# A change to a kernel

A Trainium2 kernel in Tile for eight cores. Each change is traced through the code before it is run; then its result is given, and at the end why.

## The inputs

From the reference program:

~~~python
D_MODEL = 1024
BATCH = 1
SEQ = 1024
DEPTH = 1
MIX_WIDTH = D_MODEL
POOL_CH = D_MODEL // 4
POOL_GROUPS = 4
POOL_GROUP_DIM = POOL_CH // POOL_GROUPS
POOL_WINDOWS = (2, 4, 8, 16)
CONV_CH = D_MODEL // 4
DW_CONV_LEN = 31
MEM_TOKENS = 256
MEM_HEADS = 4
MEM_CH = D_MODEL // 2
MEM_HEAD_DIM = MEM_CH // MEM_HEADS
IN_PROJ_WIDTH = POOL_CH + 2 * CONV_CH + MEM_CH
N_EXPERTS = 64
TOP_K = 8
EXPERT_DIM = D_MODEL // 4
SHARED_DIM = D_MODEL // 4
ROUTED_SCALE = 2.5
MOE_BLOCK = 128
LN_EPS = 1e-5
DEEPNORM_ALPHA = float((2 * DEPTH) ** 0.25)
DEEPNORM_BETA = float((8 * DEPTH) ** -0.25)
kernel_name = "hymba_pool_conformer_memattn_moe_deepnorm"
_drawn_inputs = setup_float32
def setup_float32(seed: int = 0) -> dict:
    key = jax.random.key(0)
    ks = jax.random.split(key, 26)
    f32 = jnp.float32
    nrm = lambda k, shape, scale: jax.random.normal(k, shape, f32) * scale
    L = DEPTH
    return {
        "x": nrm(ks[0], (BATCH, SEQ, D_MODEL), 1.0),
        "mem": nrm(ks[1], (BATCH, MEM_TOKENS, D_MODEL), 1.0),
        "w_in": nrm(ks[2], (L, D_MODEL, IN_PROJ_WIDTH), D_MODEL ** -0.5),
        "w_pool": nrm(ks[3], (L, POOL_GROUPS, POOL_GROUP_DIM, POOL_GROUP_DIM), POOL_GROUP_DIM ** -0.5),
        "pool_scale": 1.0 + nrm(ks[4], (L, POOL_CH), 0.02),
        "w_dw": nrm(ks[5], (L, DW_CONV_LEN, CONV_CH), DW_CONV_LEN ** -0.5),
        "b_dw": nrm(ks[6], (L, CONV_CH), 0.02),
        "conv_norm_g": 1.0 + nrm(ks[7], (L, CONV_CH), 0.02),
        "conv_norm_b": nrm(ks[8], (L, CONV_CH), 0.02),
        "w_kv": nrm(ks[9], (L, D_MODEL, 2 * MEM_CH), D_MODEL ** -0.5),
        "w_out": nrm(ks[10], (L, MIX_WIDTH, D_MODEL), MIX_WIDTH ** -0.5 * DEEPNORM_BETA),
        "ln1_g": 1.0 + nrm(ks[11], (L, D_MODEL), 0.02),
        "ln1_b": nrm(ks[12], (L, D_MODEL), 0.02),
        "w_router": nrm(ks[13], (L, D_MODEL, N_EXPERTS), D_MODEL ** -0.5),
        "router_bias": nrm(ks[14], (L, N_EXPERTS), 0.01),
        "w_gate": nrm(ks[15], (L, N_EXPERTS, D_MODEL, EXPERT_DIM), D_MODEL ** -0.5),
        "w_up": nrm(ks[16], (L, N_EXPERTS, D_MODEL, EXPERT_DIM), D_MODEL ** -0.5),
        "w_down": nrm(ks[17], (L, N_EXPERTS, EXPERT_DIM, D_MODEL), EXPERT_DIM ** -0.5 * DEEPNORM_BETA),
        "w_gate_sh": nrm(ks[18], (L, D_MODEL, SHARED_DIM), D_MODEL ** -0.5),
        "w_up_sh": nrm(ks[19], (L, D_MODEL, SHARED_DIM), D_MODEL ** -0.5),
        "w_down_sh": nrm(ks[20], (L, SHARED_DIM, D_MODEL), SHARED_DIM ** -0.5 * DEEPNORM_BETA),
        "ln2_g": 1.0 + nrm(ks[21], (L, D_MODEL), 0.02),
        "ln2_b": nrm(ks[22], (L, D_MODEL), 0.02),
        "mem_norm_g": 1.0 + nrm(ks[23], (D_MODEL,), 0.02),
        "mem_norm_b": nrm(ks[24], (D_MODEL,), 0.02),
    }
def setup_float32(seed=0):
    import zlib
    import numpy as np
    out = dict(_drawn_inputs(seed))
    spreads = {}
    factors = {'pool_scale': 10.256,
     'b_dw': 3.132,
     'conv_norm_g': 12.042,
     'conv_norm_b': 11.91,
     'ln2_g': 20.662,
     'ln2_b': 21.341,
     'mem_norm_g': 8.0,
     'mem_norm_b': 10.68}
    for name, (base, spread) in spreads.items():
        noise = np.random.default_rng([zlib.crc32(name.encode()), seed]).standard_normal(out[name].shape)
        drawn = base * np.exp(spread * noise) if base else spread * noise
        out[name] = __import__('jax').numpy.asarray(drawn.astype(out[name].dtype))
    for name, factor in factors.items():
        out[name] = (out[name] * factor).astype(out[name].dtype)
    return out
def setup_inputs():
    return {k: jnp.asarray(v).astype(jnp.bfloat16) for k, v in setup_float32(0).items()}
~~~

## The kernel

This version passes the check below. Parts that the changes do not touch are left out, as marked.

~~~python
import numpy as np
import ml_dtypes
import concourse.bass as bass
from concourse import mybir
F32 = mybir.dt.float32
F16 = mybir.dt.float16
BF = mybir.dt.bfloat16
U32 = mybir.dt.uint32
I32 = mybir.dt.int32
ALU = mybir.AluOpType
ACTF = mybir.ActivationFunctionType
AX = mybir.AxisListType
ALL8 = ("core_a", "core_b", "hbm")
# ... lines 14 to 35 stand in the diff
        t0 = 128 * c
        for g, w in enumerate((2, 4, 8, 16)):
            lo = w // 2
            hi = w - 1 - lo
            for t in range(128):
                a, b = max(t0 + t - lo, 0), min(t0 + t + hi + 1, 1024)
                for s in range(a, b):
                    v = 1.0 / (b - a) - (1.0 if s == t0 + t else 0.0)
                    r = s - t0
                    if 0 <= r < 128:
                        p16[c, r, g * 128 + t] = v
                    elif r < 0:
                        p16[c, r + 16, 512 + g * 128 + t] = v
                    else:
                        p16[c, r - 128 + 16, 512 + g * 128 + t] = v
        for j in range(8):
            p16[c, 8 * c + j, 1024 + j] = 1.0
        p32[c, 0:16, 0] = 0.0 if c == 0 else 1.0
# ... lines 54 to 60 stand in the diff
    return c16, p16, p32, cbf
def kernel(tc, ins, outs):
    nc = tc.nc
    x, mem = ins["x"], ins["mem"]
    out = outs[0]
    V, S, G, T, SP = nc.vector, nc.scalar, nc.gpsimd, nc.tensor, nc.sync
    c16n, p16n, p32n, cbfn = _consts()
    c16d = nc.inline_tensor(c16n)
# ... lines 69 to 71 left out
    pid = SP.partition_id()
    from contextlib import ExitStack
    with ExitStack() as es:
        dram = es.enter_context(tc.tile_pool(name="dram", bufs=1, space=bass.MemoryType.DRAM))
        cp = es.enter_context(tc.sbuf_pool(name="cp", bufs=1))
        wp = es.enter_context(tc.sbuf_pool(name="wp", bufs=1))
        pt = es.enter_context(tc.psum_pool(name="pt", bufs=2))
        pm = es.enter_context(tc.psum_pool(name="pm", bufs=3))
        pa = es.enter_context(tc.psum_pool(name="pa", bufs=3))
        def PT(shape, dt=F16):
            return pt.tile(shape, dt, name="t", tag="t")
        def PM(shape, dt=F32):
            return pm.tile(shape, dt, name="m", tag="m")
# ... lines 85 to 91 stand in the diff
        p32 = cp.tile([128, 16], F32, name="p32")
        x1 = cp.tile([128, 1024], F16, name="x1")
        zero = cp.tile([128, 1024], BF, name="zero")
        pw = cp.tile([128, 4], F32, name="pw")
        wg_e = wp.tile([128, 6, 8, 512], BF, name="wg_e")
        wd_e = wp.tile([128, 6, 2, 1024], BF, name="wd_e")
        wg_s = wp.tile([128, 8, 512], BF, name="wg_s")
        wd_s = wp.tile([128, 2, 1024], BF, name="wd_s")
        hTs = cp.tile([128, 2, 128], F16, name="hTs")
# ... lines 101 to 107 stand in the diff
        V.memset(pw[:], -0.5)
        def rstd_of(dst, var_ap, n):
            G.tensor_tensor(dst, var_ap, pw[:, 0:n], ALU.pow)
# ... lines 111 to 118 stand in the diff
            m1 = mstk.enter_context(tc.sbuf_pool(name="m1", bufs=1))
            mem_sb = m1.tile([128, 2, 1024], BF, name="mem_sb")
            wkv = m1.tile([128, 8, 128], BF, name="wkv")
            x_sb = ap.tile([128, 1024], BF, name="x_sb")
            xh = ap.tile([32, 1024], BF, name="xh")
            wout = ap.tile([128, 8, 1024], BF, name="wout")
            wdw = ap.tile([31, 256], BF, name="wdw")
            bdw = ap.tile([1, 256], BF, name="bdw")
            cng = ap.tile([128, 256], BF, name="cng")
            cnb = ap.tile([128, 256], BF, name="cnb")
            wpl = ap.tile([128, 2, 128], BF, name="wpl")
            ln1g = ap.tile([128, 1024], BF, name="ln1g")
            ln1b = ap.tile([128, 1024], BF, name="ln1b")
# ... lines 132 to 187 stand in the diff
            for q in range(2):
                ps = PT([128, 4, 256], BF)
# ... lines 190 to 202 stand in the diff
            for k in range(8):
                T.matmul(st[:, 0:256], onesbf, memT[:, k, :], start=(k == 0), stop=(k == 7))
            for k in range(8):
                T.matmul(st[:, 256:512], onesbf, sq[:, k, :], start=(k == 0), stop=(k == 7))
            cb = PM([128, 2])
            for k in range(8):
                T.matmul(cb[:, 0:1], gwh[:, k, :], onesbf[:, 0:1], start=(k == 0), stop=False)
# ... lines 210 to 237 stand in the diff
                inc = cc.remote_dma_broadcast_einops(kvg[:], kvs[:], remote_sem=cc.sems[0], repeat="R p f -> S p R f")
                cc.wait_inc(cc.sems[0], inc, acquire=[kvg[:]])
            mstk.close()
            astk = ExitStack()
            a2 = astk.enter_context(tc.sbuf_pool(name="a2", bufs=1, reuse_waits="tile"))
            xT = ap.tile([128, 8, 160], BF, name="xT")
            xhT = ap.tile([128, 8, 32], BF, name="xhT")
            V.tensor_scalar(xh[:], xh[:], p32[0:32, 0:1], None, ALU.mult)
# ... lines 246 to 252 stand in the diff
            V.tensor_copy(xT[:, :, 0:16], ps[:, :, 0:16])
            V.tensor_copy(xT[:, :, 144:160], ps[:, :, 16:32])
            S.copy(xhT[:], ps[:])
            wps = PT([128, 2, 32], BF)
            for ct in range(2):
                T.transpose(wps[:, ct, 0:31], wdw[:, ct * 128:(ct + 1) * 128], ibf[0:31, 0:31])
            wdT = ap.tile([128, 2, 32], F32, name="wdT")
# ... lines 260 to 266 stand in the diff
                vg = PM([128, 160])
                for k in range(8):
                    T.matmul(vg[:], win[:, k, 512 + ct * 128:640 + ct * 128], xT[:, k, :], start=(k == 0), stop=(k == 7))
                for k in range(8):
                    T.matmul(va[:], win[:, k, 256 + ct * 128:384 + ct * 128], xT[:, k, :], start=(k == 0), stop=(k == 7))
                th = ap.tile([128, 160], F32, name="th", tag="th", bufs=2)
                S.activation(th[:], vg[:], ACTF.Tanh, scale=0.5)
                V.scalar_tensor_tensor(glu[:, ct, :], th[:], 1.0, va[:], ALU.add, ALU.mult)
            cv = PA([128, 256])
            for ct in range(2):
# ... lines 277 to 280 left out
            mxT = ap.tile([128, 8, 128], F16, name="mxT")
            def ln_stats(src_list, name):
                st6 = ap.tile([128, len(src_list), 6], F32, name="st6" + name)
                mv = ap.tile([128, 4], F32, name="mv" + name)
# ... lines 285 to 290 left out
            mv = ln_stats([cv[:]], "c")
# ... lines 292 to 298 left out
            ps = PT([128, 2, 128])
# ... lines 300 to 304 left out
            up = PM([128, 256])
# ... lines 306 to 312 left out
            dps = PM([128, 4, 128])
            for g in range(4):
                c0 = (g // 2) * 128
                T.matmul(dps[:, g, :], uo[:, c0:c0 + 128], p16[:, g * 128:(g + 1) * 128], start=True, stop=False)
                T.matmul(dps[:, g, :], uh[:, c0:c0 + 128], p16[0:32, 512 + g * 128:640 + g * 128], start=False, stop=True)
            dT = ap.tile([128, 2, 128], F16, name="dT")
            for g in range(4):
                r0 = 64 * (g % 2)
                S.copy(dT[r0:r0 + 64, g // 2, :], dps[r0:r0 + 64, g, :])
            yp = PM([128, 2, 128])
# ... lines 323 to 329 stand in the diff
                    T.matmul(qps[:, h, :], win[:, k, 768 + h * 128:896 + h * 128], xT[:, k, 16:144], start=(k == 0), stop=(k == 7))
            qh = ap.tile([128, 4, 128], F16, name="qh")
            ql = ap.tile([128, 4, 128], F16, name="ql")
            S.copy(qh[:], qps[:])
            V.tensor_tensor(ql[:], qps[:], qh[:], ALU.subtract)
            vsb = a2.tile([128, 4, 2, 128], F16, name="vsb")
            ps = PT([128, 8, 128])
            for h in range(4):
# ... lines 338 to 341 left out
            nm = ap.tile([128, 4], F32, name="nm")
# ... lines 343 to 347 left out
            for hp in range(2):
# ... lines 349 to 361 left out
                for hh in range(2):
                    h = 2 * hp + hh
                    V.tensor_scalar(pn[:, h, :], pe[:, h, :], rden[:, h:h + 1], None, ALU.mult)
                ps = PT([128, 4, 128])
                for hh in range(2):
                    for t in range(2):
                        T.transpose(ps[:, 2 * hh + t, :], pn[:, 2 * hp + hh, 128 * t:128 * t + 128], ident)
                V.tensor_copy(pTs[:, 2 * hp:2 * hp + 2], ps[:].rearrange("p (h t) d -> p h t d", h=2))
            ops = PM([128, 4, 128])
            for h in range(4):
# ... lines 372 to 377 stand in the diff
                for c in range(8):
                    T.matmul(mp[:], mxT[:, c, :], wout[:, c, n * 512:(n + 1) * 512], start=(c == 0), stop=(c == 7))
# ... lines 380 to 386 stand in the diff
                x1T = a2.tile([128, 8, 128], F16, name="x1T")
# ... lines 388 to 394 stand in the diff
                rt = a2.tile([128, 6, 64], F32, name="rt")
                rs_ = a2.tile([128, 12], F32, name="rs_")
                gt = a2.tile([128, 64], F16, name="gt")
                S.activation(rt[:, 0, :], lg[:], ACTF.Tanh, scale=0.5)
                V.tensor_scalar(rt[:, 1, :], rt[:, 0, :], 0.5, 0.5, ALU.mult, ALU.add)
                V.tensor_tensor(rt[:, 2, :], rt[:, 1, :], rb[:], ALU.add)
                V.max(rs_[:, 0:8], rt[:, 2, :])
                V.match_replace(rt[:, 3, :], rs_[:, 0:8], rt[:, 2, :], -1e30)
                V.tensor_tensor(rt[:, 4, :], rt[:, 2, :], rt[:, 3, :], ALU.not_equal)
# ... lines 404 to 409 stand in the diff
                V.tensor_copy(gTs[:], ps[:])
                inc2 = cc.remote_dma_broadcast_einops(gTa[:], gTs[:], remote_sem=cc.sems[1], repeat="R e t -> S e R t")
                cc.wait_inc(cc.sems[1], inc2, acquire=[gTa[:]])
                cc.wait_inc(cc.sems[0], inc1, acquire=[xall[:]])
            gu = PM([128, 512])
            for k in range(8):
                T.matmul(gu[:], x1T[:, k, :], wg_s[:, k, :], start=(k == 0), stop=(k == 7))
            sg = a2.tile([128, 256], F32, name="sg")
            hs = a2.tile([128, 256], F16, name="hs")
            S.activation(sg[:], gu[:, 0:256], ACTF.Silu)
            V.tensor_tensor(hs[:], sg[:], gu[:, 256:512], ALU.mult)
            ps = PT([128, 2, 128])
            for t in range(2):
                T.transpose(ps[:, t, :], hs[:, t * 128:(t + 1) * 128], ident)
            V.tensor_copy(hTs[:], ps[:])
            astk.close()
# ... lines 426 to 535 stand in the diff
                V.tensor_copy(cnt[:, 2:3], stp[:])
                dj = bp.tile([64, NX], F32, name="dj")
                aj = bp.tile([64, NX], F32, name="aj")
                b1 = bp.tile([64, NX], F16, name="b1")
                V.tensor_scalar(dj[:], p32[0:64, 1:1 + NX], cnt[:, 2:3], None, ALU.subtract)
# ... lines 541 to 586 stand in the diff
                inc = cc.remote_dma_broadcast_einops(rec[:], part[0:1024, :], remote_sem=cc.sems[0], rearrange="R (S p) f -> S p R f")
                cc.wait_inc(cc.sems[0], inc, acquire=[rec[:]])
            r2 = fp.tile([128, 1024], F32, name="r2")
            for n in range(2):
                f = PA([128, 512])
                for t in range(2):
                    T.matmul(f[:], hTs[:, t, :], wd_s[:, t, n * 512:(n + 1) * 512], start=(t == 0), stop=False)
                for r in range(8):
                    T.matmul(f[:], ibf, rec[:, r, n * 512:(n + 1) * 512], start=False, stop=(r == 7))
                V.scalar_tensor_tensor(r2[:, n * 512:(n + 1) * 512], x1[:, n * 512:(n + 1) * 512], ALPHA, f[:], ALU.mult, ALU.add)
            st6 = fp.tile([128, 2, 6], F32, name="st6f")
            mv = fp.tile([128, 4], F32, name="mvf")
# ... lines 599 to 607 left out
            with tc.collective(replica_groups=GROUPS, shared_outs=[oall[:]], sems=1) as cc:
                inc = cc.remote_dma_broadcast_einops(oall[:], ob[:], remote_sem=cc.sems[0], repeat="R p f -> S p R f")
                cc.wait_inc(cc.sems[0], inc, acquire=[oall[:]])
            SP.dma_start(out=out[0].rearrange("(r p) f -> p r f", p=128), in_=oall[:])
~~~

## The check

Each version is built for the chip and then run in the instruction-level simulator with its race detector on. The run must end, and the outputs must be finite and agree with the reference within bounds. A version can fail by a data race, a semaphore race, a deadlock, NaN or inf, wrong values, a read of memory that it has not written, or a refusal by the build. The simulator fills memory that was never written with NaN and refuses most reads of bytes that still belong to an earlier tile. Tile gives a tile its slot at its first write; tiles of one tag take their slots in the order in which the code first writes them, while other ready work may be reordered; a deadlock over slots is found when the kernel is built.

## Change 1, to the kernel above

~~~diff
--- before.py
+++ after.py
@@ -14,22 +14,21 @@
 GROUPS = [list(range(8))]
 ALPHA = float(2 ** 0.25)
 EPS = 1e-5
-CAP = 192
-HC = 96
-NX = 6
+CAP = 128
+NX = 8
 NP = 8 + NX
 def input_shard_spec():
     return {"w_kv": (None, None, ALL8)}
 def _consts():
     c16 = np.zeros((128, 544), np.float16)
     c16[:, 0:128] = np.eye(128)
-    c16[:, 128:320] = np.arange(CAP)[None, :] + 1
+    c16[:, 128:256] = np.arange(CAP)[None, :] + 1
     c16[:, 320:448] = CAP
     c16[0:64, 448:512] = np.triu(np.ones((64, 64)), 1)
     c16[0:64, 512] = np.arange(64)
     c16[:, 513] = 1.0
     c16[:, 520:528] = np.arange(8)[None, :] * 128 + np.arange(128)[:, None] + 1
-    c16[:, 528:533] = (np.arange(5)[None, :] + 1) * CAP
+    c16[:, 528:535] = (np.arange(7)[None, :] + 1) * CAP
     p16 = np.zeros((8, 128, 1032), np.float16)
     p32 = np.zeros((8, 128, 16), np.float32)
     for c in range(8):
@@ -54,7 +53,6 @@
         p32[c, 16:32, 0] = 0.0 if c == 7 else 1.0
         p32[c, :, 1:9] = 8 * np.arange(8)[None, :] + c
         p32[c, :, 9] = 1024 + np.arange(128) + 1
-        p32[c, :, 10] = 1024 + HC + np.arange(128) + 1
     cbf = np.zeros((128, 256), ml_dtypes.bfloat16)
     cbf[:, 0:128] = np.eye(128)
     cbf[:, 128:256] = 1.0
@@ -85,7 +83,7 @@
         def PA(shape, dt=F32):
             return pa.tile(shape, dt, name="a", tag="a")
         xall = dram.tile([1024, 1024], F16, name="xall")
-        part = dram.tile([1216, 1024], BF, name="part")
+        part = dram.tile([1152, 1024], BF, name="part")
         c16 = cp.tile([128, 544], F16, name="c16")
         cbf = cp.tile([128, 256], BF, name="cbf")
         p16 = cp.tile([128, 1032], F16, name="p16")
@@ -101,7 +99,7 @@
         ln2g = cp.tile([128, 1024], BF, name="ln2g")
         ln2b = cp.tile([128, 1024], BF, name="ln2b")
         ident = c16[:, 0:128]
-        iota1 = c16[:, 128:320]
+        iota1 = c16[:, 128:256]
         ibf = cbf[:, 0:128]
         onesbf = cbf[:, 128:256]
         V.memset(zero[:], 0.0)
@@ -111,8 +109,8 @@
         with tc.sbuf_pool(name="ap", bufs=1) as ap:
             win = ap.tile([128, 8, 1280], BF, name="win")
             diag = ap.tile([128, 2, 31, 128], BF, name="diag")
-            vecs = ap.tile([32, 128], BF, name="vecs")
-            vT = ap.tile([128, 32], BF, name="vT")
+            vecs = ap.tile([2, 128], BF, name="vecs")
+            vT = ap.tile([128, 2], BF, name="vT")
             kvg = ap.tile([128, 8, 512], F16, name="kvg")
             kvs = ap.tile([128, 512], F16, name="kvs")
             mstk = ExitStack()
@@ -132,56 +130,74 @@
             wr = ap.tile([128, 8, 64], BF, name="wr")
             rb = ap.tile([128, 64], BF, name="rb")
             V.memset(vecs[:], 0.0)
+            rows = wg_e[0:1, 5, :, :].rearrange("p k c -> p (k c)").rearrange("p (i f) -> p i f", i=4)
+            gbm = ap.tile([128, 2, 8], BF, name="gbm")
             V.memset(wpl[:], 0.0)
+            wgd = ins["w_gate"][0].rearrange("e (k p) c -> p e k c", p=128)
+            wud = ins["w_up"][0].rearrange("e (k p) c -> p e k c", p=128)
+            wdd = ins["w_down"][0].rearrange("e (k p) c -> p e k c", p=128)
+            thr = SP.alloc_register("thr")
+            landed = []
+            def paced(out_, in_, probe):
+                if len(landed) >= 3:
+                    SP.reg_load(thr, landed[-3])
+                SP.dma_start(out=out_, in_=in_)
+                landed.append(probe.bitcast(I32))
+            def load_expert(ev, wgt, wdt):
+                paced(wgt[:, :, 0:256], wgd[:, bass.ds(ev, 1), :, :].rearrange("p o k c -> p (o k) c"), wgt[0:1, 0, 0:2])
+                paced(wgt[:, :, 256:512], wud[:, bass.ds(ev, 1), :, :].rearrange("p o k c -> p (o k) c"), wgt[0:1, 0, 256:258])
+                paced(wdt, wdd[:, bass.ds(ev, 1), :, :].rearrange("p o k c -> p (o k) c"), wdt[0:1, 0, 0:2])
+            def zeros(i):
+                n = 2 if i < 4 else 1
+                SP.dma_start(out=part[256 * i:256 * i + 128 * n, :].rearrange("(a p) f -> p a f", p=128),
+                             in_=zero[:].unsqueeze(1).to_broadcast([128, n, 1024]))
+            win_v = ins["w_in"][0].rearrange("(k p) c -> p k c", p=128)
+            wout_v = ins["w_out"][0].rearrange("(k p) c -> p k c", p=128)
+            sp_order = ExitStack()
+            sp_order.enter_context(tc.manual_schedule(engines={mybir.EngineType.SP}))
+            SP.dma_start(out=mem_sb[:], in_=mem[0].rearrange("(t p) d -> p t d", p=128))
             SP.dma_start(out=cbf[:], in_=cbfd[:, :])
-            SP.dma_start(out=mem_sb[:], in_=mem[0].rearrange("(t p) d -> p t d", p=128))
-            SP.dma_start(out=vecs[0:8, :], in_=ins["mem_norm_g"][:].rearrange("(k p) -> k p", p=128))
-            SP.dma_start(out=vecs[8:16, :], in_=ins["mem_norm_b"][:].rearrange("(k p) -> k p", p=128))
-            SP.dma_start(out=vecs[16:18, :], in_=ins["pool_scale"][0].rearrange("(k p) -> k p", p=128))
-            SP.dma_start(out=wkv[:], in_=ins["w_kv"][0].rearrange("(k p) c -> p k c", p=128))
+            SP.dma_start(out=wkv[:], in_=ins["w_kv"][0].rearrange("(p k) c -> p k c", k=8))
+            SP.dma_start(out=gbm[:, 0, :], in_=ins["mem_norm_g"][:].rearrange("(p k) -> p k", k=8))
+            SP.dma_start(out=gbm[:, 1, :], in_=ins["mem_norm_b"][:].rearrange("(p k) -> p k", k=8))
             SP.dma_start(out=wdw[:], in_=ins["w_dw"][0])
             SP.dma_start(out=x_sb[:], in_=x[0, bass.ds(pid * 128, 128), :])
             SP.dma_start(out=xh[0:16, :], in_=x[0, bass.ds((pid * 128 + 1008) % 1024, 16), :])
             SP.dma_start(out=xh[16:32, :], in_=x[0, bass.ds((pid * 128 + 128) % 1024, 16), :])
             SP.dma_start(out=p32[:], in_=p32d[bass.ds(pid, 1), :, :].rearrange("o p f -> p (o f)"))
+            paced(win[:, :, 256:768], win_v[:, :, 256:768], win[0:1, 0, 256:258])
+            SP.dma_start(out=vecs[:], in_=ins["pool_scale"][0].rearrange("(k p) -> k p", p=128))
+            paced(win[:, :, 768:1280], win_v[:, :, 768:1280], win[0:1, 0, 768:770])
             SP.dma_start(out=c16[:], in_=c16d[:, :])
-            win_v = ins["w_in"][0].rearrange("(k p) c -> p k c", p=128)
-            SP.dma_start(out=win[:, :, 256:768], in_=win_v[:, :, 256:768])
-            SP.dma_start(out=win[:, :, 0:256], in_=win_v[:, :, 0:256])
-            SP.dma_start(out=win[:, :, 768:1280], in_=win_v[:, :, 768:1280])
+            paced(win[:, :, 0:256], win_v[:, :, 0:256], win[0:1, 0, 0:2])
+            SP.dma_start(out=bdw[:], in_=ins["b_dw"][0:1, :])
+            SP.dma_start(out=cng[:], in_=ins["conv_norm_g"][0:1, :].to_broadcast([128, 256]))
+            SP.dma_start(out=cnb[:], in_=ins["conv_norm_b"][0:1, :].to_broadcast([128, 256]))
             SP.dma_start(out=p16[:], in_=p16d[bass.ds(pid, 1), :, :].rearrange("o p f -> p (o f)"))
-            SP.dma_start(out=bdw[:], in_=ins["b_dw"][0:1, :])
             for g in range(4):
                 r0 = 64 * (g % 2)
                 SP.dma_start(out=wpl[r0:r0 + 64, g // 2, r0:r0 + 64], in_=ins["w_pool"][0, g])
-            SP.dma_start(out=cng[:], in_=ins["conv_norm_g"][0:1, :].to_broadcast([128, 256]))
-            SP.dma_start(out=cnb[:], in_=ins["conv_norm_b"][0:1, :].to_broadcast([128, 256]))
-            SP.dma_start(out=wout[:], in_=ins["w_out"][0].rearrange("(k p) c -> p k c", p=128))
-            SP.dma_start(out=ln1g[:], in_=ins["ln1_g"][0:1, :].to_broadcast([128, 1024]))
-            SP.dma_start(out=ln1b[:], in_=ins["ln1_b"][0:1, :].to_broadcast([128, 1024]))
+            for c in range(4):
+                paced(wout[:, 2 * c:2 * c + 2, :], wout_v[:, 2 * c:2 * c + 2, :], wout[0:1, 2 * c, 0:2])
+            for i, nm in enumerate(("ln1_g", "ln1_b", "ln2_g", "ln2_b")):
+                SP.dma_start(out=rows[:, i, :], in_=ins[nm][0:1, :])
             SP.dma_start(out=wr[:], in_=ins["w_router"][0].rearrange("(k p) c -> p k c", p=128))
             SP.dma_start(out=rb[:], in_=ins["router_bias"][0:1, :].to_broadcast([128, 64]))
-            SP.dma_start(out=wg_s[:, :, 0:256], in_=ins["w_gate_sh"][0].rearrange("(k p) c -> p k c", p=128))
-            SP.dma_start(out=wg_s[:, :, 256:512], in_=ins["w_up_sh"][0].rearrange("(k p) c -> p k c", p=128))
-            SP.dma_start(out=wd_s[:], in_=ins["w_down_sh"][0].rearrange("(k p) c -> p k c", p=128))
-            wgd = ins["w_gate"][0].rearrange("e (k p) c -> p e k c", p=128)
-            wud = ins["w_up"][0].rearrange("e (k p) c -> p e k c", p=128)
-            wdd = ins["w_down"][0].rearrange("e (k p) c -> p e k c", p=128)
-            def load_expert(ev, wgt, wdt):
-                SP.dma_start(out=wgt[:, :, 0:256], in_=wgd[:, bass.ds(ev, 1), :, :].rearrange("p o k c -> p (o k) c"))
-                SP.dma_start(out=wgt[:, :, 256:512], in_=wud[:, bass.ds(ev, 1), :, :].rearrange("p o k c -> p (o k) c"))
-                SP.dma_start(out=wdt, in_=wdd[:, bass.ds(ev, 1), :, :].rearrange("p o k c -> p (o k) c"))
-            for e in range(6):
+            paced(wg_s[:, :, 0:256], ins["w_gate_sh"][0].rearrange("(k p) c -> p k c", p=128), wg_s[0:1, 0, 0:2])
+            paced(wg_s[:, :, 256:512], ins["w_up_sh"][0].rearrange("(k p) c -> p k c", p=128), wg_s[0:1, 0, 256:258])
+            paced(wd_s[:], ins["w_down_sh"][0].rearrange("(k p) c -> p k c", p=128), wd_s[0:1, 0, 0:2])
+            load_expert(pid * 8, wg_e[:, 0], wd_e[:, 0])
+            load_expert(pid * 8 + 1, wg_e[:, 1], wd_e[:, 1])
+            gtbits = cp.tile([1, 1], I32, name="gtbits")
+            SP.reg_load(thr, gtbits[:])
+            for e in range(2, 6):
                 load_expert(pid * 8 + e, wg_e[:, e], wd_e[:, e])
-                if e == 0:
-                    for i in range(4):
-                        SP.dma_start(out=part[256 * i:256 * (i + 1), :].rearrange("(a p) f -> p a f", p=128), in_=zero[:].unsqueeze(1).to_broadcast([128, 2, 1024]))
-                    SP.dma_start(out=part[1024:1152, :], in_=zero[:])
-                    SP.dma_start(out=part[1152:1216, :], in_=zero[0:64, :])
-            SP.dma_start(out=ln2g[:], in_=ins["ln2_g"][0:1, :].to_broadcast([128, 1024]))
-            SP.dma_start(out=ln2b[:], in_=ins["ln2_b"][0:1, :].to_broadcast([128, 1024]))
-            vps = PT([128, 32], BF)
-            T.transpose(vps[:], vecs[:], ibf[0:32, 0:32])
+                if e == 2:
+                    for i in range(5):
+                        zeros(i)
+            sp_order.close()
+            vps = PT([128, 2], BF)
+            T.transpose(vps[:], vecs[:], ibf[0:2, 0:2])
             V.tensor_copy(vT[:], vps[:])
             memT = m1.tile([128, 8, 256], BF, name="memT")
             sq = m1.tile([128, 8, 256], F16, name="sq")
@@ -190,13 +206,13 @@
                 for k in range(4):
                     for t in range(2):
                         T.transpose(ps[:, k, 128 * t:128 * t + 128],
-                                    mem_sb[:, t, (4 * q + k) * 128:(4 * q + k + 1) * 128], ibf)
+                                    mem_sb[:, t, :].rearrange("p (d k) -> p k d", k=8)[:, 4 * q + k, :], ibf)
                 V.tensor_copy(memT[:, 4 * q:4 * q + 4, :], ps[:])
                 S.activation(sq[:, 4 * q:4 * q + 4, :], ps[:], ACTF.Square, scale=1.0 / 16.0)
             prod = m1.tile([128, 8, 128], F32, name="prod")
             gwh = m1.tile([128, 8, 128], F16, name="gwh")
             gwl = m1.tile([128, 8, 128], F16, name="gwl")
-            V.tensor_tensor(prod[:], wkv[:], vT[:, 0:8].unsqueeze(2).to_broadcast([128, 8, 128]), ALU.mult)
+            V.tensor_tensor(prod[:], wkv[:], gbm[:, 0, :].unsqueeze(2).to_broadcast([128, 8, 128]), ALU.mult)
             V.tensor_copy(gwh[:], prod[:])
             V.tensor_tensor(gwl[:], prod[:], gwh[:], ALU.subtract)
             st = PM([128, 512])
@@ -210,28 +226,25 @@
             for k in range(8):
                 T.matmul(cb[:, 0:1], gwl[:, k, :], onesbf[:, 0:1], start=False, stop=(k == 7))
             for k in range(8):
-                T.matmul(cb[:, 1:2], wkv[:, k, :], vT[:, 8 + k:9 + k], start=(k == 0), stop=(k == 7))
+                T.matmul(cb[:, 1:2], wkv[:, k, :], gbm[:, 1, k:k + 1], start=(k == 0), stop=(k == 7))
             kvp = PM([128, 256])
             for k in range(8):
                 T.matmul(kvp[:], gwh[:, k, :], memT[:, k, :], start=(k == 0), stop=False)
             for k in range(8):
                 T.matmul(kvp[:], gwl[:, k, :], memT[:, k, :], start=False, stop=(k == 7))
-            mu = m1.tile([128, 256], F32, name="mu")
+            t1 = m1.tile([128, 256], F32, name="t1")
             msq = m1.tile([128, 256], F32, name="msq")
             var = m1.tile([128, 256], F32, name="var")
-            rsm = var
             cbs = ap.tile([128, 2], F32, name="cbs")
-            V.tensor_scalar(mu[:], st[:, 0:256], 1.0 / 1024, None, ALU.mult)
-            V.tensor_tensor(msq[:], mu[:], mu[:], ALU.mult)
+            S.activation(msq[:], st[:, 0:256], ACTF.Square, scale=1.0 / 1024)
+            V.tensor_scalar(cbs[:, 0:1], cb[:, 0:1], -1.0 / 1024, None, ALU.mult)
+            V.tensor_copy(cbs[:, 1:2], cb[:, 1:2])
             V.scalar_tensor_tensor(var[:], st[:, 256:512], 0.25, msq[:], ALU.mult, ALU.subtract)
             V.tensor_scalar(var[:], var[:], 0.0, EPS, ALU.max, ALU.add)
             S.activation(var[:], var[:], ACTF.Sqrt)
-            V.reciprocal(rsm[:], var[:])
-            V.tensor_scalar(cbs[:, 0:1], cb[:, 0:1], -1.0, None, ALU.mult)
-            V.tensor_copy(cbs[:, 1:2], cb[:, 1:2])
-            t1 = msq
-            V.scalar_tensor_tensor(t1[:], mu[:], cbs[:, 0:1], kvp[:], ALU.mult, ALU.add)
-            V.tensor_tensor(t1[:], t1[:], rsm[:], ALU.mult)
+            S.copy(msq[:], kvp[:])
+            V.scalar_tensor_tensor(t1[:], st[:, 0:256], cbs[:, 0:1], msq[:], ALU.mult, ALU.add)
+            V.tensor_tensor(t1[:], t1[:], var[:], ALU.divide)
             V.tensor_scalar(kvs[:, 0:256], t1[:], cbs[:, 1:2], None, ALU.add)
             V.scalar_tensor_tensor(kvs[:, 256:512], t1[:], cbs[:, 1:2], kvs[:, 0:256], ALU.add, ALU.subtract)
             with tc.collective(replica_groups=GROUPS, shared_outs=[kvg[:]], sems=1) as cc:
@@ -246,7 +259,7 @@
             ps = PT([128, 8, 128], BF)
             for k in range(8):
                 T.transpose(ps[:, k, :], x_sb[:, k * 128:(k + 1) * 128], ibf)
-            V.tensor_copy(xT[:, :, 16:144], ps[:])
+            S.copy(xT[:, :, 16:144], ps[:])
             ps = PT([128, 8, 32], BF)
             for k in range(8):
                 T.transpose(ps[:, k, :], xh[:, k * 128:(k + 1) * 128], ibf[0:32, 0:32])
@@ -260,7 +273,12 @@
             V.tensor_scalar(wdT[:, :, 0:31], wps[:, :, 0:31], 0.5, None, ALU.mult)
             for ct in range(2):
                 for k in range(31):
-                    V.tensor_scalar(diag[:, ct, k, :], ibf, wdT[:, ct, k:k + 1], None, ALU.mult)
+                    if k % 3 == 0:
+                        V.tensor_scalar(diag[:, ct, k, :], ibf, wdT[:, ct, k:k + 1], None, ALU.mult)
+                    elif k % 3 == 1:
+                        S.activation(diag[:, ct, k, :], ibf, ACTF.Copy, scale=wdT[:, ct, k:k + 1])
+                    else:
+                        G.tensor_scalar(diag[:, ct, k, :], ibf, wdT[:, ct, k:k + 1], None, ALU.mult)
             glu = ap.tile([128, 2, 160], F16, name="glu")
             for ct in range(2):
                 va = PM([128, 160])
@@ -323,7 +341,7 @@
             for c in range(2):
                 T.matmul(yp[:, c, :], wpl[:, c, :], dT[:, c, :], start=True, stop=True)
             for c in range(2):
-                V.tensor_scalar(mxT[:, c, :], yp[:, c, :], vT[:, 16 + c:17 + c], None, ALU.mult)
+                V.tensor_scalar(mxT[:, c, :], yp[:, c, :], vT[:, c:c + 1], None, ALU.mult)
             qps = PM([128, 4, 128])
             for h in range(4):
                 for k in range(8):
@@ -372,6 +390,11 @@
                 for t in range(2):
                     T.matmul(ops[:, h, :], vsb[:, h, t, :], pTs[:, h, t, :], start=(t == 0), stop=(t == 1))
             S.copy(mxT[:, 4:8, :], ops[:])
+            for i, t_ in enumerate((ln1g, ln1b, ln2g, ln2b)):
+                for n in range(2):
+                    bps = PA([128, 512])
+                    T.matmul(bps[:], onesbf[0:1, :], rows[:, i, n * 512:(n + 1) * 512], start=True, stop=True)
+                    S.copy(t_[:, n * 512:(n + 1) * 512], bps[:])
             r1 = a2.tile([128, 1024], F32, name="r1")
             for n in range(2):
                 mp = PA([128, 512])
@@ -380,7 +403,9 @@
                 V.scalar_tensor_tensor(r1[:, n * 512:(n + 1) * 512], x_sb[:, n * 512:(n + 1) * 512], ALPHA, mp[:], ALU.mult, ALU.add)
             mv = ln_stats([r1[:, 0:512], r1[:, 512:1024]], "1")
             V.scalar_tensor_tensor(r1[:], r1[:], mv[:, 0:1], ln1g[:], ALU.subtract, ALU.mult)
-            V.scalar_tensor_tensor(x1[:], r1[:], mv[:, 3:4], ln1b[:], ALU.mult, ALU.add)
+            for n in range(2):
+                hs_ = slice(n * 512, (n + 1) * 512)
+                V.scalar_tensor_tensor(x1[:, hs_], r1[:, hs_], mv[:, 3:4], ln1b[:, hs_], ALU.mult, ALU.add)
             gTa = cp.tile([64, 8, 128], F16, name="gTa")
             with tc.collective(replica_groups=GROUPS, shared_outs=[xall[:], gTa[:]], sems=2) as cc:
                 inc1 = cc.remote_dma_broadcast_einops(xall[:], x1[:], remote_sem=cc.sems[0], repeat="R p f -> S (R p) f")
@@ -388,7 +413,8 @@
                 ps = PT([128, 8, 128])
                 for k in range(8):
                     T.transpose(ps[:, k, :], x1[:, k * 128:(k + 1) * 128], ident)
-                S.copy(x1T[:], ps[:])
+                S.copy(x1T[:, 0:4, :], ps[:, 0:4, :])
+                V.tensor_copy(x1T[:, 4:8, :], ps[:, 4:8, :])
                 lg = PM([128, 64])
                 for k in range(8):
                     T.matmul(lg[:], x1T[:, k, :], wr[:, k, :], start=(k == 0), stop=(k == 7))
@@ -404,6 +430,7 @@
                 V.scalar_tensor_tensor(rt[:, 5, :], rt[:, 1, :], 1.0, rt[:, 4, :], ALU.mult, ALU.mult, accum_out=rs_[:, 8:9])
                 V.reciprocal(rs_[:, 9:10], rs_[:, 8:9])
                 V.tensor_scalar(gt[:], rt[:, 5, :], rs_[:, 9:10], 2.5, ALU.mult, ALU.mult)
+                V.tensor_copy(gtbits[:], rs_[0:1, 9:10])
                 ps = PT([64, 128])
                 T.transpose(ps[:], gt[:], ident)
                 gTs = a2.tile([64, 128], F16, name="gTs")
@@ -426,110 +453,93 @@
         with ExitStack() as bs:
             bp = bs.enter_context(tc.sbuf_pool(name="bp", bufs=1, reuse_waits="tile"))
             b2 = bs.enter_context(tc.sbuf_pool(name="b2", bufs=2, reuse_waits="tile"))
+            b3 = bs.enter_context(tc.sbuf_pool(name="b3", bufs=3, reuse_waits="tile"))
             b6 = bs.enter_context(tc.sbuf_pool(name="b6", bufs=6, reuse_waits="tile"))
             b4 = bs.enter_context(tc.sbuf_pool(name="b4", bufs=4, reuse_waits="tile"))
             wg_f = bp.tile([128, 2, 8, 512], BF, name="wg_f")
             wd_f = bp.tile([128, 2, 2, 1024], BF, name="wd_f")
-            for e in range(2):
-                load_expert(pid * 8 + 6 + e, wg_f[:, e], wd_f[:, e])
             gflat = gTa[:].rearrange("e r t -> e (r t)")
             mask = bp.tile([64, 1024], F16, name="mask")
             incl = bp.tile([64, 1024], F16, name="incl")
             P1 = bp.tile([64, 1024], F16, name="P1")
-            V.tensor_scalar(mask[:], gflat, 0.0, None, ALU.is_gt)
-            V.tensor_tensor_scan(incl[:], mask[:], mask[:], 0.0, ALU.add, ALU.max)
-            V.tensor_tensor(P1[:], incl[:], mask[:], ALU.mult)
             sel = bp.tile([64, NP], F16, name="sel")
-            V.tensor_copy(sel[:, 0:8], p16[0:64, 1024:1032])
             Psel = bp.tile([128, 8, NP], F32, name="Psel")
             TG = bp.tile([128, 8, NP, 2], F16, name="TG")
-            V.tensor_copy(TG[:, :, :, 0], c16[:, 520:528].unsqueeze(2).to_broadcast([128, 8, NP]))
+            ejs = bp.tile([1, NX + 1], I32, name="ejs")
             def tables(lo, hi):
-                n = hi - lo
-                psl = PM([128, 8, 2, n])
+                psl = PM([128, 8, 2, hi - lo])
                 for tt in range(8):
                     T.matmul(psl[:, tt, 0, :], P1[:, tt * 128:(tt + 1) * 128], sel[:, lo:hi], start=True, stop=True)
                     T.matmul(psl[:, tt, 1, :], gTa[:, tt, :], sel[:, lo:hi], start=True, stop=True)
                 return psl
-            psl = tables(0, 8)
-            V.tensor_copy(Psel[:, :, 0:8], psl[:, :, 0, :])
-            V.tensor_copy(TG[:, :, 0:8, 1], psl[:, :, 1, :])
-            def index(i):
+            def onehot(i):
                 R = b2.tile([128, 8, CAP], F16, name="R")
                 for tt in range(8):
                     V.tensor_scalar(R[:, tt, :], iota1, Psel[:, tt, i:i + 1], None, ALU.is_equal)
-                tb = PM([HC, 2, 2])
-                for c in range(2):
-                    for tt in range(8):
-                        T.matmul(tb[:, c, :], R[:, tt, c * HC:(c + 1) * HC], TG[:, tt, i, :], start=(tt == 0), stop=(tt == 7))
-                gi = b6.tile([HC, 2], U32, name="gi")
-                si = b6.tile([HC, 2], U32, name="si")
-                zf = b6.tile([HC, 4], F32, name="zf")
-                V.tensor_scalar(gi[:], tb[:, :, 0], -1.0, 0.0, ALU.add, ALU.max)
-                V.scalar_tensor_tensor(zf[:, 0:2], tb[:, :, 0], 0.0, p32[0:HC, 9:11], ALU.is_equal, ALU.mult)
-                V.scalar_tensor_tensor(si[:], tb[:, :, 0], -1.0, zf[:, 0:2], ALU.add, ALU.add)
-                V.tensor_copy(zf[:, 2:4], tb[:, :, 1])
-                xg = []
-                for c in range(2):
-                    xc = b4.tile([HC, 1024], F16, name="xg%d" % c)
-                    G.indirect_dma_start(out=xc[:], out_offset=None, in_=xall[:, :],
-                                         in_offset=bass.IndirectOffsetOnAxis(ap=gi[:, c:c + 1], axis=0))
-                    xg.append(xc)
+                return R
+            def index(i, R):
+                tb = PM([CAP, 2])
+                for tt in range(8):
+                    T.matmul(tb[:], R[:, tt, :], TG[:, tt, i, :], start=(tt == 0), stop=(tt == 7))
+                gi = b6.tile([CAP, 1], U32, name="gi")
+                si = b6.tile([CAP, 1], U32, name="si")
+                zf = b6.tile([CAP, 2], F32, name="zf")
+                V.tensor_scalar(gi[:], tb[:, 0:1], -1.0, 0.0, ALU.add, ALU.max)
+                V.tensor_scalar(zf[:, 0:1], tb[:, 0:1], 0.0, p32[:, 9:10], ALU.is_equal, ALU.mult)
+                V.scalar_tensor_tensor(si[:], tb[:, 0:1], -1.0, zf[:, 0:1], ALU.add, ALU.add)
+                V.tensor_copy(zf[:, 1:2], tb[:, 1:2])
+                xg = b4.tile([CAP, 1024], F16, name="xg")
+                G.indirect_dma_start(out=xg[:], out_offset=None, in_=xall[:, :],
+                                     in_offset=bass.IndirectOffsetOnAxis(ap=gi[:, 0:1], axis=0))
                 return xg, si, zf
             def weights(i):
                 if i < 6:
                     return wg_e[:, i], wd_e[:, i]
                 if i < 8:
                     return wg_f[:, i - 6], wd_f[:, i - 6]
-                wgt = b2.tile([128, 8, 512], BF, name="wgx")
-                wdt = b2.tile([128, 2, 1024], BF, name="wdx")
+                wgt = b3.tile([128, 8, 512], BF, name="wgx")
+                wdt = b3.tile([128, 2, 1024], BF, name="wdx")
                 load_expert(SP.value_load(ejs[0:1, i - 8:i - 7], min_val=0, max_val=63), wgt, wdt[:])
                 return wgt[:], wdt[:]
             def xpose(xg):
-                xgT = b2.tile([128, 8, 2, HC], F16, name="xgT")
-                for q in range(2):
-                    ps = PT([128, 4, 2, HC])
-                    for k in range(4):
-                        for c in range(2):
-                            T.transpose(ps[:, k, c, :], xg[c][:, (4 * q + k) * 128:(4 * q + k + 1) * 128], ident[0:HC, 0:HC])
-                    S.copy(xgT[:, 4 * q:4 * q + 4], ps[:])
+                ps = PT([128, 8, CAP])
+                for k in range(8):
+                    T.transpose(ps[:, k, :], xg[:, k * 128:(k + 1) * 128], ident)
+                xgT = b2.tile([128, 8, CAP], F16, name="xgT")
+                S.copy(xgT[:], ps[:])
                 return xgT
             def hidden(xgT, wg):
-                xf = xgT[:].rearrange("p k c n -> p k (c n)")
                 gp = PM([128, 2, CAP])
                 up = PM([128, 2, CAP])
                 for j in range(2):
                     for k in range(8):
-                        T.matmul(gp[:, j, :], wg[:, k, j * 128:(j + 1) * 128], xf[:, k, :], start=(k == 0), stop=(k == 7))
+                        T.matmul(gp[:, j, :], wg[:, k, j * 128:(j + 1) * 128], xgT[:, k, :], start=(k == 0), stop=(k == 7))
                 sg = b2.tile([128, 2, CAP], F32, name="sg")
                 S.activation(sg[:], gp[:], ACTF.Silu)
                 for j in range(2):
                     for k in range(8):
-                        T.matmul(up[:, j, :], wg[:, k, 256 + j * 128:384 + j * 128], xf[:, k, :], start=(k == 0), stop=(k == 7))
+                        T.matmul(up[:, j, :], wg[:, k, 256 + j * 128:384 + j * 128], xgT[:, k, :], start=(k == 0), stop=(k == 7))
                 hT = b2.tile([128, 2, CAP], BF, name="hT")
                 V.tensor_tensor(hT[:], sg[:], up[:], ALU.mult)
                 return hT
-            prev = []
             def down(hT, wd, zf, si):
-                cur = []
-                for c in range(2):
-                    y = b4.tile([HC, 1024], BF, name="y%d" % c)
-                    for n in range(2):
-                        yp = PA([HC, 512])
-                        for t in range(2):
-                            T.matmul(yp[:], hT[:, t, c * HC:(c + 1) * HC], wd[:, t, n * 512:(n + 1) * 512], start=(t == 0), stop=(t == 1))
-                        if n == 0:
-                            V.tensor_scalar(y[:, 0:512], yp[:], zf[:, 2 + c:3 + c], None, ALU.mult)
-                        else:
-                            S.activation(y[:, 512:1024], yp[:], ACTF.Copy, scale=zf[:, 2 + c:3 + c])
-                    G.indirect_dma_start(out=part[:, :], out_offset=bass.IndirectOffsetOnAxis(ap=si[:, c:c + 1], axis=0),
-                                         in_=y[:], in_offset=None, compute_op=ALU.add)
+                y = b3.tile([CAP, 1024], BF, name="y")
+                for n in range(2):
+                    yp = PA([CAP, 512])
+                    for t in range(2):
+                        T.matmul(yp[:], hT[:, t, :], wd[:, t, n * 512:(n + 1) * 512], start=(t == 0), stop=(t == 1))
+                    if n == 0:
+                        V.tensor_scalar(y[:, 0:512], yp[:], zf[:, 1:2], None, ALU.mult)
+                    else:
+                        S.activation(y[:, 512:1024], yp[:], ACTF.Copy, scale=zf[:, 1:2])
+                G.indirect_dma_start(out=part[:, :], out_offset=bass.IndirectOffsetOnAxis(ap=si[:, 0:1], axis=0),
+                                     in_=y[:], in_offset=None, compute_op=ALU.add)
             def extras():
                 cnt = bp.tile([64, 4], F32, name="cnt")
                 kk = bp.tile([64, 8], F32, name="kk")
                 xe = bp.tile([64, 1], F16, name="xe")
                 V.tensor_copy(cnt[:, 0:1], incl[:, 1023:1024])
-                V.tensor_scalar(kk[:, 0:5], c16[0:64, 528:533], cnt[:, 0:1], 0.0, ALU.is_lt, ALU.add, accum_out=cnt[:, 1:2])
+                V.tensor_scalar(kk[:, 0:7], c16[0:64, 528:535], cnt[:, 0:1], 0.0, ALU.is_lt, ALU.add, accum_out=cnt[:, 1:2])
                 V.tensor_copy(xe[:], cnt[:, 1:2])
                 stp = PM([64, 1])
                 T.matmul(stp[:], c16[0:64, 448:512], xe[:], start=True, stop=True)
@@ -541,46 +551,56 @@
                 V.tensor_scalar(aj[:], dj[:], 0.0, None, ALU.is_ge)
                 V.scalar_tensor_tensor(sel[:, 8:NP], dj[:], cnt[:, 1:2], aj[:], ALU.is_lt, ALU.mult)
                 V.scalar_tensor_tensor(b1[:], dj[:], 1.0, sel[:, 8:NP], ALU.add, ALU.mult)
-                bjp = PM([128, 16])
+                bjp = PM([128, 2 * NX + 1])
                 T.matmul(bjp[:, 0:NX], c16[0:64, 320:448], b1[:], start=True, stop=True)
-                T.matmul(bjp[0:1, 8:8 + NX], c16[0:64, 512:513], sel[:, 8:NP], start=True, stop=True)
-                T.matmul(bjp[0:1, 14:15], c16[0:64, 513:514], xe[:], start=True, stop=True)
-                ejs = bp.tile([1, 8], I32, name="ejs")
+                T.matmul(bjp[0:1, NX:2 * NX], c16[0:64, 512:513], sel[:, 8:NP], start=True, stop=True)
+                T.matmul(bjp[0:1, 2 * NX:2 * NX + 1], c16[0:64, 513:514], xe[:], start=True, stop=True)
                 bjs = bp.tile([128, NX], F32, name="bjs")
-                V.tensor_copy(ejs[:, 0:7], bjp[0:1, 8:15])
+                V.tensor_copy(ejs[:], bjp[0:1, NX:2 * NX + 1])
                 V.tensor_copy(bjs[:], bjp[:, 0:NX])
                 psl = tables(8, NP)
                 V.tensor_tensor(Psel[:, :, 8:NP], psl[:, :, 0, :], bjs[:].unsqueeze(1).to_broadcast([128, 8, NX]), ALU.subtract)
                 V.tensor_copy(TG[:, :, 8:NP, 1], psl[:, :, 1, :])
-                return ejs
             ET = mybir.EngineType
-            with tc.manual_schedule(engines={ET.PE, ET.Pool, ET.DVE, ET.Activation}):
-                NF = 9
-                tabs = [index(0), index(1)]
-                ejs = extras()
-                tabs.append(index(2))
+            with tc.manual_schedule(engines={ET.PE, ET.Pool, ET.DVE, ET.Activation, ET.SP}):
+                NF = 12
+                V.tensor_copy(sel[:, 0:8], p16[0:64, 1024:1032])
+                V.tensor_copy(TG[:, :, :, 0], c16[:, 520:528].unsqueeze(2).to_broadcast([128, 8, NP]))
+                V.tensor_scalar(mask[:], gflat, 0.0, None, ALU.is_gt)
+                V.tensor_tensor_scan(incl[:], mask[:], mask[:], 0.0, ALU.add, ALU.max)
+                V.tensor_tensor(P1[:], incl[:], mask[:], ALU.mult)
+                psl = tables(0, 8)
+                V.tensor_copy(Psel[:, :, 0:8], psl[:, :, 0, :])
+                V.tensor_copy(TG[:, :, 0:8, 1], psl[:, :, 1, :])
+                tabs = [index(0, onehot(0))]
+                tabs.append(index(1, onehot(1)))
+                extras()
+                tabs.append(index(2, onehot(2)))
+                for e in range(2):
+                    load_expert(pid * 8 + 6 + e, wg_f[:, e], wd_f[:, e])
                 xT_ = xpose(tabs[0][0])
                 wdp = hp = None
                 for i in range(NF):
                     wg, wd = weights(i)
                     nx = xpose(tabs[i + 1][0]) if i + 1 < NF else None
+                    R = onehot(i + 3) if i + 3 < NF else None
                     h = hidden(xT_, wg)
-                    if i + 3 < NF:
-                        tabs.append(index(i + 3))
+                    if R is not None:
+                        tabs.append(index(i + 3, R))
                     if i:
                         down(hp, wdp, tabs[i - 1][2], tabs[i - 1][1])
                     xT_, hp, wdp = nx, h, wd
                 down(hp, wdp, tabs[NF - 1][2], tabs[NF - 1][1])
-            nxr = nc.values_load(ejs[0:1, 6:7], min_val=0, max_val=48)
+            nxr = nc.values_load(ejs[0:1, NX:NX + 1], min_val=0, max_val=64)
             def more(j):
                 if j >= NX:
                     return
                 with tc.If(nxr > 8 * j):
-                    xg, si, zf = index(8 + j)
+                    xg, si, zf = index(8 + j, onehot(8 + j))
                     wg, wd = weights(8 + j)
                     down(hidden(xpose(xg), wg), wd, zf, si)
                     more(j + 1)
-            more(1)
+            more(NF - 8)
         with tc.sbuf_pool(name="fp", bufs=1) as fp:
             rec = fp.tile([128, 8, 1024], BF, name="rec")
             with tc.collective(replica_groups=GROUPS, shared_outs=[rec[:]], sems=1) as cc:
~~~

### Trace

1. The diff, hunk by hunk.
   - Constants: CAP 192→128, NX 6→8, HC gone; `c16` iota is 128 wide, multiples of CAP at 528:535; `p32` column 10 dropped.
   - `part` 1216→1152 rows; `iota1` 128 wide; `vecs`/`vT` hold 2 rows/columns.
   - SP block: `rows` is a view of `wg_e[0:1, 5]`; new `gbm`, `thr`, `landed`, `paced`, `zeros`, `gtbits`; every load sits under a manual SP order.
   - Memory K/V: channels split as `(p k)`; the statistics are rewritten with `msq`, `t1`, `var`.
   - `xT` copy and `diag` are spread over engines; `vT` index changes.
   - `ln1g`, `ln1b`, `ln2g`, `ln2b` are built by matmul from `rows` in PA banks.
   - `x1` and `x1T` are written in halves; `gtbits` is written after `rs_[:, 9:10]`.
   - Experts: one 128-row chunk per block, `b3` pool, `extras` for NX=8, NF=12, SP under manual order, `more(NF - 8)`.

2. Constants. The iota fills 128:256 with 1..128. Columns 528:535 hold 128, 256, …, 896: seven columns, inside 544, and `kk[:, 0:7]` fits its 8 columns. `p32[:, 1:9]` has 8 columns, matching `1:1 + NX` = 1:9. `p32[:, 9]` is 1025..1152, so an empty slot p scatters to -1 + 1025 + p = 1024+p, at most 1151, inside 1152 rows. Closed by these numbers.

3. Zeroing `part`. For i=0, rows 0:256; i=3, rows 768:1024; i=4 with n=1, rows 1024:1152. All 1152 rows are covered once.

4. K/V path. Is the contraction consistent under the new channel order? `wkv` puts channel 8p+k at (p, k); `mem_sb[...].rearrange("p (d k) -> p k d", k=8)` gives channel 8d+k on row d of block k; `gbm` uses the same split. Consistent. `Square` with scale 1/1024 on the sum gives mu². `sq` carries 1/256, and 0.25/256 = 1/1024. `t1 = st·(-cb/1024) + kvp`, then a division by the root. `st`, `cb`, `kvp` hold the three PM slots together. The fused op reads `st` from PSUM and `msq` from SBUF, so only one tensor comes from PSUM, as the Trainium skill's PSUM page demands.

5. Pacing. `SP.reg_load(thr, landed[-3])` first runs at the fourth paced load, and reads `win[0:1, 0, 256:258]`, which the first paced load wrote earlier in the code. A middle trip, the first `wout` piece, also has three written probes. The probes are two bf16 values, one int32. Each read follows its writer, so the tracked dependency supplies the wait.

6. `gtbits`. The lines are `gtbits = cp.tile([1, 1], I32, name="gtbits")` and, directly after, `SP.reg_load(thr, gtbits[:])`. Who writes those four bytes before this read? A search of the printed lines gives one writer, `V.tensor_copy(gtbits[:], rs_[0:1, 9:10])`, which stands much later, inside the collective after the router. No memset and no DMA fills it.

7. Could Tile take the later write as the source of the load? Dependencies are recorded per instruction from the access history as the code is traced. At the `reg_load` the history of `gtbits` is empty, so no read-after-write edge exists. The later copy gets only a write-after-read edge: it must follow the load. The manual SP order fixes the load before experts 2..5 and adds no edge from VectorE. The load therefore precedes the only write on every schedule, and the tile, which takes its slot at its first write, has none when it is read. This is a read of memory never written.

8. Might that read be harmless because `thr` is never used? The value does not feed an address. Yet the check counts the read of unwritten memory itself. The lines left out around 69 to 71 stand before the pools exist and cannot write `gtbits`.

9. `rows`. `wg_e[0:1, 5]` holds 8·512 = 4096 values, four rows of 1024, loaded from `ln1_g` to `ln2_b`. The loop `for e in range(2, 6)` then reaches e=5, whose `load_expert(pid * 8 + 5, wg_e[:, 5], ...)` writes columns 0:256 and 256:512 of all k, covering all of `rows`. The matmul `T.matmul(bps[:], onesbf[0:1, :], rows[:, i, ...])` is traced after that. By code order its latest writers are the expert's gate and up loads, so `ln1g` would take expert weights from partition 0 in place of the norm gains. The held position of the `reg_load` was evidently meant to part these, but no edge makes the matmul precede the overwrite. A second fault: finite wrong values.

10. Extra experts. `ejs` is now a [1, 9] tile: bjp columns 8:17 give eight ids and the total. `bjp` has 17 columns; `weights(8)` reads `ejs[0:1, 0:1]` after `extras()` wrote it. NF=12 covers blocks 8..11, and `more(4)` tests `nxr > 32`; eight cores times four is 32, so the count agrees.

11. Expert shapes and slots. `PT([128, 8, CAP])` in F16 is 8·128·2 = 2048 bytes, one bank. `gp` and `up` take 1024 bytes each. `xg` has 4 slots: `index(i + 3)` comes after `xpose(tabs[i+1])`, so the live blocks stay within four. `si` and `zf` have 6, and block i-1 is used while i+3 is made: five live.

12. `diag` on G reads `ibf` and `wdT`, both SBUF, and writes SBUF; the GPSIMD rule against PSUM is met. `bps` in PA rotates over three slots, each freed by its `S.copy`.

13. Weighing. The `gtbits` read before any write is certain in code order and is met early, at build or when SP reaches it, before any output. A slot cycle found by the build is a possible other face of it. The overwritten `rows` would show only in the final comparison. The forecast is a failed check by a read of unwritten memory.

Verdict before the run: it reads memory that it has not written, or goes out of bounds (chance of passing: 4 in 100).

### Result

The version deadlocked.

~~~text
concourse.bass_interp.DeadlockException: Deadlock detected!
Tile wgx_2256 (needed by I-2226, BassTileConditionalBlock from kernel.py::598) is waiting for a slot of tag 'wgx' (without tag= or offset=, a tile's tag is its name) of pool 'b3' (bufs=3); only 2 of that tag's slots are held (by wgx_2024, wgx_2148), but this control-flow block can't start until as many are free as its body uses.
If the tiles on a line above must be live at the same time, raise bufs= for their tag or give some of them another tag.
Core 0, ins I-2946, BassTileRelease from test.py::544 deadlocked waiting for instruction I-2269, InstTensorLoad from kernel.py::143 to complete in instruction I-2946
Core 0, ins I-2946, BassTileRelease from test.py::544 deadlocked waiting for instruction I-2267, InstTensorLoad from kernel.py::143 to complete in instruction I-2946
Core 0 deadlocked waiting for tile slot wgx_2256 (space=SB, bytes=1048576, tag=Some("wgx_b3_858")) in instruction I-2226
~~~

## Trying a fix

The conditional block I-2226 is `more(5)`, nested in the arm of `more(4)`; it needs `wgx_2256` and cannot start until enough `wgx` slots are free. Release I-2946 waits for I-2267 and I-2269, loads at line 143, `SP.reg_load(thr, landed[-3])`. Within its arm, `paced` takes its first probes from block 12, so both loads read the gate and up halves of `wgx_2148`. The block waits for a slot that such a read inside an arm, of a tile made outside it, holds; the pacing line of the change sets this cycle off. Probes must not cross into an arm, so each arm clears `landed`; more buffers would only pad the cycle. Steps 6, 7 and 9 hold too: `gtbits` is loaded before its writer and expert 5 overwrites `rows`. That load and experts 2 to 5 must stand after the router.

~~~diff
--- before.py
+++ after.py
@@ -190,10 +190,4 @@
             load_expert(pid * 8 + 1, wg_e[:, 1], wd_e[:, 1])
             gtbits = cp.tile([1, 1], I32, name="gtbits")
-            SP.reg_load(thr, gtbits[:])
-            for e in range(2, 6):
-                load_expert(pid * 8 + e, wg_e[:, e], wd_e[:, e])
-                if e == 2:
-                    for i in range(5):
-                        zeros(i)
             sp_order.close()
             vps = PT([128, 2], BF)
@@ -439,4 +433,11 @@
                 cc.wait_inc(cc.sems[1], inc2, acquire=[gTa[:]])
                 cc.wait_inc(cc.sems[0], inc1, acquire=[xall[:]])
+            with tc.manual_schedule(engines={mybir.EngineType.SP}):
+                SP.reg_load(thr, gtbits[:])
+                for e in range(2, 6):
+                    load_expert(pid * 8 + e, wg_e[:, e], wd_e[:, e])
+                    if e == 2:
+                        for i in range(5):
+                            zeros(i)
             gu = PM([128, 512])
             for k in range(8):
@@ -598,4 +599,5 @@
                 with tc.If(nxr > 8 * j):
                     xg, si, zf = index(8 + j, onehot(8 + j))
+                    landed.clear()
                     wg, wd = weights(8 + j)
                     down(hidden(xpose(xg), wg), wd, zf, si)
~~~

Each arm now makes three paced loads on an empty list, so none reads an outer tile and the releases of `wgx` and `wdx` no longer wait for the block. The `gtbits` load follows its writer, and expert 5 follows the matmuls that read `rows`. No tile or byte is added. Risks left are the slots of the nested arms, the second manual SP order, and numerical faults in the rewritten memory path that the deadlock hid. Chance of passing: 72 in 100.

The patched version stopped with an error in the simulator.

~~~text
concourse.bass_interp.WorkerFailure: Worker process crashed during simulation: 1 (exit code 1), 2 (exit code 1), 3 (exit code 1), 4 (exit code 1), 5 (exit code 1), 6 (exit code 1), 7 (exit code 1), 8 (exit code 1)
Worker 1 raised NotImplementedError: DVE TensorTensor wait:S[Activation_88]>=5 out=[dt.float32@t1_315_set:[[256, 128], [1, 256]]] in=[dt.float32@t1_315_set:[[256, 128], [1, 256]], dt.float32@var_317_set:[[256, 128], [1, 256]]] op=AluOpType.divide  update:S[DVE_88]++1 layer=timed_kernel: divide has no VectorE implementation on trn2 (neuron-cc rejects it); use GpSimd
(The other workers' errors are in this exception's `raised`, and on stderr.)
~~~

### A second try, on top of the first

The run shows the first try's fault gone: the build finished and the simulator started. Another fault that the deadlock hid now shows. All eight workers crashed; worker 1, the only one printed in full, names a DVE TensorTensor on `t1` and `var` with op `divide`, which has no VectorE implementation on trn2. That is `V.tensor_tensor(t1[:], t1[:], var[:], ALU.divide)`, where the change replaced a reciprocal and a product by one division. A repair must supply the same quotient by operations the engine has. The message offers GpSimd; `V.reciprocal` in place on `var`, then `ALU.mult`, is chosen because the version before the change already ran that pair on `var` and this product. `var` has no later reader, and no other printed line uses `ALU.divide`.

~~~diff
--- before.py
+++ after.py
@@ -239,5 +239,6 @@
             S.copy(msq[:], kvp[:])
             V.scalar_tensor_tensor(t1[:], st[:, 0:256], cbs[:, 0:1], msq[:], ALU.mult, ALU.add)
-            V.tensor_tensor(t1[:], t1[:], var[:], ALU.divide)
+            V.reciprocal(var[:], var[:])
+            V.tensor_tensor(t1[:], t1[:], var[:], ALU.mult)
             V.tensor_scalar(kvs[:, 0:256], t1[:], cbs[:, 1:2], None, ALU.add)
             V.scalar_tensor_tensor(kvs[:, 256:512], t1[:], cbs[:, 1:2], kvs[:, 0:256], ALU.add, ALU.subtract)
~~~

After the square root `var` is at least the root of `EPS`, so its reciprocal is finite, and the product equals the wanted quotient up to rounding. No tile is added, and both instructions are of kinds that the passing kernel used on the same shapes. What remains is whatever the early crash still hides: another unsupported operation, a race in the paced loads, the expert blocks of 128 rows, or a wrong value in the new channel order. Chance of passing: 80 in 100.

The patched version passed the check.

The run confirms the repairs of both tries together; no chip ran the version, and moving `gtbits` and experts 2 to 5 was not tested alone. The two patches cure both reported faults, giving up the single division, all pacing inside the arms and the loads of experts 2 to 5 before the router. "more buffers would only pad the cycle" is wrong: enough free slots would let the block start. "Probes must not cross into an arm" is too strict for the same reason: a probe may cross where the arm does not need its tile's slot. "experts 2 to 5 must stand after the router" overstates: only expert 5 overwrites `rows`.

## Why change 1 failed

Two rules decide the runs. The first is in the language of Tile and the first message: a tile is released only after all its accessors, and an `If` block is one unit that cannot start while it lacks slots that its body needs. An access inside the block to a rotating tile made outside can therefore hold the very slot that the block needs. Before the change `load_expert` was plain DMAs with no probes, so an arm's loads read no earlier weight tile. Why a second `wgx` slot was still held is not pinned down. That build stopped while instructions were being ordered, so no program existed and nothing reached a chip.

The second rule is in the second message: `divide` has no VectorE implementation on trn2. The engine has the reciprocal and the product, which the first kernel used in that place. In this check the fault showed only once the simulator ran; its message adds that neuron-cc rejects the operation.

The trace in hindsight. Step 5 is where the deadlock was missed: it tried the fourth paced load and then the first `wout` piece as a middle trip, though these are one and the same load, and closed with "Each read follows its writer", never running the last trips, where `landed` carries into `tc.If`. Step 10 checked `nxr > 32` but not which tiles that arm reads. Step 11 counted the slots of `xg`, `si` and `zf` but never those of `wgx` in `b3`.

Step 4 followed the arithmetic of the division and the PSUM inputs, but did not ask whether VectorE has `divide`; that stopped the second run.

Step 7 called the `gtbits` load a read of memory never written, and step 13 ranked it as certain and met early and called a slot cycle "a possible other face of it". The deadlock did not come from that load, so the forecast named the wrong kind of failure. Step 9's reading of `rows` follows from the code order. Neither was reported by a run: the first try moved the load and experts 2 to 5 before the simulator had run, and the patched version passed with both mended.

To carry over. When a helper keeps a list of earlier tiles and reads an old entry on each call, follow that list into every `tc.If` that calls the helper: a read inside the arm of a rotating tile made outside holds the slot that the arm may itself need before it can start. When a change swaps an operation, also check that the engine it is issued on has it.
